# A change to a kernel

A Trainium2 kernel in raw Bass. Each change is traced through the code before it is run; then its result is given, and at the end why.

## The inputs

From the reference program:

~~~python
D_MODEL = 2048
BATCH = 1
SEQ = 256
DEPTH = 2
DEC_BATCH = 8
DEC_SEQ = 1
PAST_LEN = 256
PAGE_SIZE = 128
N_EVEN = (DEPTH + 1) // 2
N_ODD = DEPTH // 2
BLOCK = 128
SB_HEADS = 8
SB_HEAD_DIM = D_MODEL // 16
SB_W = SB_HEADS * SB_HEAD_DIM
SB_BIAS_INIT = -6.0
RET_HEADS = 8
RET_DK = D_MODEL // 16
RET_DV = 2 * RET_DK
RET_QK_W = RET_HEADS * RET_DK
RET_V_W = RET_HEADS * RET_DV
RET_ROPE_BASE = 10000.0
AB_IN = 3 * SB_W + 2 * RET_QK_W + 2 * RET_V_W
AB_OUT = SB_W + RET_V_W
SSM_EXPAND = 2
SSM_D_INNER = SSM_EXPAND * D_MODEL
SSM_HEAD_DIM = 64
SSM_HEADS = SSM_D_INNER // SSM_HEAD_DIM
SSM_GROUPS = 8
SSM_HPG = SSM_HEADS // SSM_GROUPS
SSM_D_STATE = 128
SSM_CONV = 4
SSM_CONV_DIM = SSM_D_INNER + 2 * SSM_GROUPS * SSM_D_STATE
SSM_IN = SSM_D_INNER + SSM_CONV_DIM + SSM_HEADS
D_FF = 11 * D_MODEL // 4
FFN_CONV = 3
LN_EPS = 1e-5
NORM_EPS = 1e-5
DN_ALPHA = (2 * DEPTH) ** 0.25
DN_BETA = (8 * DEPTH) ** -0.25
~~~

The reference program's inputs, by name, type and shape:

~~~text
x_prompt: float32 [1, 256, 2048]
x_sample: float32 [8, 1, 2048]
cache_k: float32 [1, 20, 128, 8, 128]
cache_v: float32 [1, 20, 128, 8, 128]
page_table: int32 [8, 2]
state_ret: float32 [1, 8, 8, 128, 256]
state_ssm: float32 [1, 8, 64, 64, 128]
state_ssm_conv: float32 [1, 8, 3, 6144]
state_ffn_conv: float32 [2, 8, 2, 11264]
ln1_g: float32 [2, 2048]
ln1_b: float32 [2, 2048]
ln2_g: float32 [2, 2048]
ln2_b: float32 [2, 2048]
w_in_ab: float32 [1, 2048, 9216]
w_out_ab: float32 [1, 3072, 2048]
sb_bias: float32 [1, 8]
w_in_ssd: float32 [1, 2048, 10304]
conv_w_ssd: float32 [1, 4, 6144]
conv_b_ssd: float32 [1, 6144]
dt_bias: float32 [1, 64]
a_log: float32 [1, 64]
d_skip: float32 [1, 64]
norm_w_ssd: float32 [1, 4096]
w_out_ssd: float32 [1, 4096, 2048]
w_up: float32 [2, 2048, 11264]
conv_w_ffn: float32 [2, 3, 11264]
conv_b_ffn: float32 [2, 11264]
w_down: float32 [2, 5632, 2048]
~~~

## The kernel

This version passes the check below. Parts that the changes do not touch are left out, as marked.

~~~python
from contextlib import ExitStack
import math
import numpy as np
import concourse.bass as bass
from concourse import mybir
F32 = mybir.dt.float32
F32R = mybir.dt.float32r
I32 = mybir.dt.int32
ALU = mybir.AluOpType
ACT = mybir.ActivationFunctionType
AX = mybir.AxisListType
P = 128
D = 2048
SEQ = 256
NB = 8
T = SEQ + NB
KT = D // P
H = 8
# ... lines 19 to 25 left out
SSM_IN = 2 * D
XST = SSM_IN // P
G = 8
CT = XST + 2 * G
NH = 64
HD = 64
ALPHA = float((2 * DEPTH) ** 0.25)
EPS = 1e-5
SCALE = float(128 ** -0.5)
GAMMA = [1.0 - 2.0 ** (-5.0 - h) for h in range(H)]
QA, VR, KA, VA, QR, KR = 0, 8, 24, 32, 40, 48
AB_TILES = 56
BM, CM, XS = 0, 8, 16
CK = 4
CN = 4
CW = CK * CN * P
NRAW = 6
# ... lines 43 to 76 left out
        for _ in range(ph.iters):
# ... lines 78 to 88 left out
            last[s] = n
        return out
    return {ph.name: ph for ph in phases}, phases, c, uses, previous(raw), previous(hi)
PHASES, ORDER, CHUNKS, USES, RAW_PREV, HI_PREV = plan()
CONST = {}
def const_layout():
# ... lines 95 to 101 stand in the diff
CONST_W = const_layout()
def constants():
    c = np.zeros((P, CONST_W), np.float32)
    def put(name, a):
        c[:, CONST[name][0]:CONST[name][1]] = a
    j = np.arange(P)
    put("ident", np.eye(P))
    put("ones", np.ones((P, P)))
    put("upper", (j[:, None] >= j[None, :]))
    rot = np.zeros((P, P))
    for m in range(64):
        rot[m + 64, m] = -1.0
        rot[m, m + 64] = 1.0
    put("rot", rot)
# ... lines 116 to 122 stand in the diff
    inv = (np.float32(10000.0) ** (-np.linspace(0.0, 1.0, half, dtype=np.float32))).astype(np.float32)
    pos = np.concatenate([np.arange(SEQ), np.full(NB, PAST)]).astype(np.float32)
    ang = (pos[None, :] * inv[:, None]).astype(np.float32)
    cos, sin = np.cos(ang, dtype=np.float32), np.sin(ang, dtype=np.float32)
    cos, sin = np.concatenate([cos, cos]), np.concatenate([sin, sin])
    put("cosq", cos)
    put("sinq", sin)
    put("cosk", cos * np.float32(SCALE))
    put("sink", sin * np.float32(SCALE))
# ... lines 132 to 136 left out
def param_layout():
    at = 0
    for name, width in (("lng", 4 * KT), ("lnb", 4 * KT), ("sbias", H), ("fcw", DEPTH * 3 * 2 * FT),
                        ("fcb", DEPTH * 2 * FT), ("scw", 4 * CT), ("scb", CT), ("dskip", XST),
                        ("normw", XST), ("dtb", 1), ("alog", 1)):
# ... lines 142 to 144 left out
PARAM_W = param_layout()
OUT_SHAPES = {
    "y": (P, KT, T), "kv": (P, 2 * H, T), "retp": (P, H, 256), "rets": (NB, P, H * 256),
    "ssmp": (P, XST, P), "ssms": (NB, P, SSM_IN),
    "sconv": (P, CT, 11), "sconv_old": (P, CT, 2, NB), "fconv": (DEPTH, P, 2 * FT, 10),
# ... lines 150 to 168 stand in the diff
    def sb(name, shape, dt=F32):
        return ctx.enter_context(nc.sbuf_tensor(name, shape, dt))
    def sem(name):
        return ctx.enter_context(nc.semaphore(name))
    with ctx:
        NHB = 3
        NRB = 5
        with nc.sbuf_tensor("lo", [P, NRAW, CW], F32R) as lo:
            pass
# ... lines 178 to 183 stand in the diff
        pj = sb("pj", [P, AB_TILES * T])
        hi = sb("hi", [P, NHI, CW], F32R)
# ... lines 186 to 191 stand in the diff
        lsum = sb("lsum", [P, T])
        pages_sb = sb("pages", [1, NB * NPG], I32)
        x = x_[:, :].rearrange("p (t n) -> p t n", n=T)
        pt = pj[:, :].rearrange("p (t n) -> p t n", n=T)
        ident, ones = cons[:, 0:P], cons[:, P:2 * P]
        eps_col, one_col = small[:, 0:1], small[:, 1:2]
        def par_of(name):
            return par[:, PARAM[name][0]:PARAM[name][1]]
        lng = par_of("lng").rearrange("p (l t) -> p l t", t=KT)
# ... lines 201 to 205 left out
        def carve(tensor, at, *shape):
            n = int(np.prod(shape))
            v = tensor[:, at:at + n]
            if len(shape) == 2:
                v = v.rearrange("p (a b) -> p a b", a=shape[0])
            elif len(shape) == 3:
                v = v.rearrange("p (a b c) -> p a b c", a=shape[0], b=shape[1])
            return v, at + n
        fst, at = carve(pj, FT * T, 2 * FT, 2, NB)
        fsum, at = carve(pj, at, 2 * FT, NB)
        fnew, at = carve(pj, at, 2 * FT, 10)
        sst, at = carve(pj, CT * T, CT, 3, NB)
        ssum, at = carve(pj, at, CT, NB)
        snew, at = carve(pj, at, CT, 11)
        ftmp = stage[:, :, :].rearrange("p a b -> p (a b)")[:, 0:2 * FT * NB].rearrange("p (a b) -> p a b", b=NB)
        stmp = stage[:, :, :].rearrange("p a b -> p (a b)")[:, 0:CT * NB].rearrange("p (a b) -> p a b", b=NB)
        acc = [ctx.enter_context(nc.psum_tensor(f"acc{n}", [P, 512], F32)) for n in range(4)]
        aux = [ctx.enter_context(nc.psum_tensor(f"aux{n}", [P, 512], F32)) for n in range(4)]
        banks = [aux, acc]
        at = 0
        upper, at = carve(work, at, P)
        rot, at = carve(work, at, P)
        mask, at = carve(work, at, 384)
        cap, at = carve(work, at, 384)
        trig, at = carve(work, at, 4, T)
        decay, at = carve(work, at, H, 384)
        tend, at = carve(work, at, H, 2)
# ... lines 233 to 237 left out
        for _ in range(2):
# ... lines 239 to 244 left out
        for _ in range(2):
# ... lines 246 to 252 left out
        for _ in range(NPB):
            v, at = carve(work, at, H, P)
            page.append(v)
        retp, _ = carve(pj, KA * T, H, 256)
        assert at <= 3 * KT * T, (at, 3 * KT * T)
        at = att0
        s0buf = []
        for _ in range(NRB):
            v, at = carve(work, at, H // 2, 256)
            s0buf.append(v)
        vts, at = carve(work, at, 2048)
        assert at <= 3 * KT * T
        kts, _ = carve(work, c1 - c0 - H * 2 - H * 384, 1024)
        ktm = [carve(work, c1 - c0 - H * 2 - H * 384 + 1024 * (1 + n), 1024)[0] for n in range(2)]
        silg = pt[:, KA:KA + 2 * H, :]
# ... lines 268 to 276 stand in the diff
        wendT, at = carve(work, at, SEQ)
        nctok, at = carve(work, at, 2, NH)
        dtok, at = carve(work, at, 2, NH)
        wend, at = carve(work, at, 2, NH)
        dts, at = carve(work, at, NH)
        cds, at = carve(work, at, NH)
        cdbc, at = carve(work, at, NB, NH)
# ... lines 284 to 289 stand in the diff
        xw0, at = carve(work, at, 2, 512)
        cbm = [cbm0, carve(stage_, 384, 384)[0]]
# ... lines 292 to 298 stand in the diff
            esb.append(v)
        wsb = []
        for _ in range(NW):
            v, at = carve(work, at, 384)
            wsb.append(v)
# ... lines 304 to 313 stand in the diff
            hbuf.append(v)
        assert at <= 3 * KT * T, at
        lsq = pt[:, 0:KT, :]
        lrt = pt[:, KT, :]
        conv_silu0 = {0: 0, "ssd": FT // 2, 1: FT // 2 + CT // CN}
        tap0 = {0: 0, "ssd": 2 * FT, 1: 2 * FT + 2 * CT}
# ... lines 320 to 323 left out
        def row_of(n, rows):
            return ident[0:rows, n:n + 1].to_broadcast([rows, P])
# ... lines 326 to 331 left out
        R = {n: sem(n) for n in SIGNALS}
# ... lines 333 to 335 left out
        def load_chunk(eng, ph, i, j):
# ... lines 337 to 340 left out
            src = d["w"][c] if isinstance(c, int) else d["w"][bass.ds(c, 1)].rearrange("a p f -> (a p) f")
# ... lines 342 to 377 left out
        def split_loop(eng, ph, split, src, evac, first=0, end=None, led=0):
# ... lines 379 to 428 left out
        def _(sp):
# ... lines 430 to 438 left out
        def _(pool):
# ... lines 440 to 490 left out
            def ffn(layer):
                pool.wait_ge(used, PHASES[f"up{layer}"].chunk0)
                if layer == 0:
                    pool.wait_ge(R["kv_out"], 16)
                else:
                    pool.wait_ge(R["sconv_out"], 32)
                pool.dma_start(fst, d["fst"][layer]).then_inc(R["ffn_state_in"], 16)
                up = PHASES[f"up{layer}"]
                pool.wait_ge(drained, 4 * (up.panel0 + up.iters * up.panels) + 4)
                pool.wait_ge(R["ffn_state_in"], 16 * (layer + 1))
                pool.dma_start(d["fconv"][layer], fnew).then_inc(R["ffn_out"], 16)
                pool.dma_start(d["fconv_old"][layer], fst[:, :, 1, :]).then_inc(R["ffn_out"], 16)
            ffn(0)
            pool.wait_ge(R["ffn_out"], 32)
            pool.wait_ge(used, PHASES["dt"].chunk0)
            pool.dma_start(sst, d["sst"]).then_inc(R["sconv_in"], 16)
            pool.wait_ge(R["ln_a"], 2 * (KT // 2))
            pool.wait_ge(R["ln_d"], 2 * (KT // 2))
            pool.dma_start(d["xsave"], x_[:, :]).then_inc(R["x_out"], 16)
            for n in range(8):
                pool.wait_ge(drained, 4 * (PHASES["ssd"].panel0 + 12 + n) + 8)
                pool.wait_ge(R["gate_in"], 16)
                pool.dma_start(d["gate"][:, 4 * n:4 * n + 4, :], stage[:, :, :]).then_inc(R["gate_out"], 16)
            pool.wait_ge(R["sconv_in"], 16)
            pool.dma_start(d["sconv"], snew).then_inc(R["sconv_out"], 16)
            pool.dma_start(d["sconv_old"], sst[:, :, 1:3, :]).then_inc(R["sconv_out"], 16)
# ... lines 517 to 523 stand in the diff
                    pool.wait_ge(R["ss_y"], u - NHB + 1)
                    pool.wait_ge(R[f"ss_out{u % NHB}"], 16 * (u // NHB))
                pool.dma_start(hbuf[u % NHB], d["ssm0"][b][:, half * 2048:half * 2048 + 2048])\
                    .then_inc(R[f"ss_in{u % NHB}"], 16)
            units = 2 * NB
            state_load(0)
# ... lines 530 to 540 stand in the diff
                pool.dma_start(d["ssms"][b][:, half * 2048:half * 2048 + 2048], hbuf[u % NHB])\
# ... lines 542 to 548 stand in the diff
                    pool.wait_ge(R["g_z"], g)
                pool.dma_start(zg, d["gate"][:, 4 * g:4 * g + 4, :]).then_inc(R["z_in"], 16)
                pool.wait_ge(R["g_stc"], g + 1)
                pool.dma_start(d["ssmp"][:, 4 * g:4 * g + 4, :], hst).then_inc(R["g_out"], 16)
            pool.wait_ge(R["g_n"], XST)
            pool.wait_ge(R["g_out"], 16 * G)
            pool.dma_start(x_[:, :], d["xsave"]).then_inc(R["x_back"], 16)
            ffn(1)
            pool.wait_ge(R["ln_a"], 4 * (KT // 2))
            pool.wait_ge(R["ln_d"], 4 * (KT // 2))
            pool.dma_start(d["y"], x_[:, :]).then_inc(R["y_out"], 16)
            pool.wait_ge(R["y_out"], 16)
            pool.wait_ge(R["ffn_out"], 64)
            pool.wait_ge(R["rt_out"], 16)
            pool.wait_ge(R["kv_out"], 16)
        @block.scalar
        def _(act):
            a = act.activation
            def apart(eng):
                eng.wait_ge(R["consts_in"], 48)
            def copy_tiles(eng, ph, i, pb, q):
                for n in range(CN):
# ... lines 571 to 574 left out
                    a(dst, acc[n][:, 0:T], ACT.Copy).then_inc(drained, 1)
# ... lines 576 to 583 left out
            def conv_base(w, bias, dst, silu):
# ... lines 585 to 611 left out
            def sb_values(h):
                bk = banks[h % 2]
# ... lines 614 to 641 left out
            for t in range(H + 1):
                if t < H:
                    h, bk = t, banks[t % 2]
# ... lines 645 to 648 left out
                    for c in range(2):
                        ins = a(ktw[h % 2][:, c, :], bk[1][:, c * P:c * P + P], ACT.Identity,
                                scale=tend[:, h, c:c + 1])
# ... lines 652 to 662 left out
            for q in range(2):
                ins = a(kts[0:NB, q * 512:q * 512 + 512], aux[q][0:NB, :], ACT.Copy)
# ... lines 665 to 699 left out
                    eng.wait_ge(R["ffn_tile"], q + (layer * (FT // 2) + 1))
# ... lines 701 to 703 left out
                act.wait_ge(R["ffn_tile"], (layer + 1) * (FT // 2) + 1)
                split_loop(act, down, split_hi, pt, no_evac)
            act.wait_ge(R["rn_a"], H)
            act.wait_ge(R["sb_ycopy"], H + 1)
# ... lines 708 to 714 left out
            a(dtraw[:, :], acc[0][0:NH, 0:T], ACT.Identity, bias=par_of("dtb")[0:NH, :]).then_inc(drained, 4)
# ... lines 716 to 718 left out
            def xbc_silu(q):
                v = pt[:, q * CN:q * CN + CN, :] if isinstance(q, int) else pt[:, bass.ds(q * CN, CN), :]
                a(v, v, ACT.Silu).then_inc(R["conv_silu"], 1)
            act.wait_ge(R["ssd_sum"], 5)
            split_loop(act, PHASES["ssd"], split_hi, None, conv_base(scw[:, 3, :], scb, xbc_tile, xbc_silu), 0, 6,
                       led=LOOK)
            split_loop(act, PHASES["ssd"], split_hi, None, gate_tiles(4), 6, 10)
            act.wait_ge(R["dt_c"], 1)
            a(dte[0:NH, :], dte[0:NH, :], ACT.Exp).then_inc(R["dt_a"], 1)
            act.wait_ge(R["dt_a"], 1)
            a(dte[0:NH, :], dte[0:NH, :], ACT.Ln, bias=one_col[0:NH, :]).then_inc(R["dt_a"], 1)
            a(acol[0:NH, :], par_of("alog")[0:NH, :], ACT.Exp).then_inc(R["dt_a"], 1)
# ... lines 731 to 754 stand in the diff
            norm(2, True, lead[2])
            ffn(1)
            norm(3, False)
        @block.vector
        def _(dve):
            tt, ts, stt = dve.tensor_tensor, dve.tensor_scalar, dve.scalar_tensor_tensor
            def no_evac(eng, ph, i, pb, q):
                pass
            def residual(l):
                def evac(eng, ph, i, pb, q):
                    for n in range(CN):
# ... lines 766 to 768 left out
                        stt(v, v, ALPHA, acc[n][:, 0:T], ALU.mult, ALU.add).then_inc(drained, 1)
                    for n in range(CN):
                        eng.wait_ge(drained, i.at(4 * ph.panels, 4 * (ph.panel0 + pb) + 4 + n + 1))
                        eng.wait_ge(R["ln_sum"], q * CN + (17 * l + n + 1))
                        t = q * CN + n
                        v = x[:, t, :] if isinstance(t, int) else x[:, bass.ds(t, 1), :].rearrange("p a n -> p (a n)")
                        tt(lsum[:, :], lsum[:, :], v, ALU.add).then_inc(R["ln_sum"], 1)
                return evac
            def clear_sum(l):
                if l:
                    dve.wait_ge(R["ln_var"], l)
                dve.memset(lsum[:, :], 0.0).then_inc(R["ln_sum"], 1)
            def taps(w, sums, new, tap0, conv0, dst, width, after):
                def evac(eng, ph, i, pb, q):
                    for n in range(CN):
# ... lines 784 to 792 left out
                        for k in range(1, width):
                            if k > 1:
                                eng.wait_ge(R["conv_tap"], q * (CN * (width - 2)) + (tap + k - 1))
                            ins = stt(y[:, k:SEQ], h[:, 0:SEQ - k], one(w[:, width - 1 - k, :]), y[:, k:SEQ],
# ... lines 797 to 800 left out
            dve.memset(small[:, 7:8], 1.0).then_inc(R["ffn_tile"], 1)
# ... lines 802 to 816 left out
                tt(tile, tile, cos, ALU.mult).then_inc(R["rot_c"], 1)
                dve.wait_ge(R["rot_m"], m + 1)
                dve.wait_ge(R["rot_c"], m + 1)
                tt(tile, tile, t, ALU.add).then_inc(R["rot_done"], 1)
            dve.wait_ge(R["rot_done"], 2 * H)
            def sb_neg(h, n=384):
                zs, e, _ = temps[h % 2]
# ... lines 824 to 834 left out
            def sb_arg(h, n=384):
                zs, e, _ = (v[:, 0:n] for v in temps[h % 2])
# ... lines 837 to 870 left out
                    dve.tensor_copy(retp[:, h, :], banks[h % 2][0][:, 0:256]).then_inc(R["rt_stc"], 1)
            dve.wait_ge(R["page_used"], 2 * NB * NPG)
            part = temps[1][0][:, 0:NB * H]
            dve.tensor_copy(part, acc[3][:, NB * H:2 * NB * H]).then_inc(R["sb_part"], 1)
# ... lines 875 to 917 left out
                dve.tensor_reduce(lsum[:, :], by_token(lsq), AX.X, ALU.add).then_inc(R["ln_sqsum"], 1)
# ... lines 919 to 944 left out
                    tt(v, stage[:, 0:2, :], stage[:, 2:4, :], ALU.mult).then_inc(R["ffn_tile"], 1)
# ... lines 946 to 948 left out
                dve.wait_ge(R["ffn_tile"], (layer + 1) * (FT // 2) + 1)
# ... lines 950 to 960 left out
            tt(ssum, sst[:, :, 0, :], wb(0), ALU.mult).then_inc(R["ssd_sum"], 1)
            for k in (1, 2):
                tt(stmp, sst[:, :, k, :], wb(k), ALU.mult).then_inc(R["ssd_sum"], 1)
                dve.wait_ge(R["ssd_sum"], 2 * k)
                tt(ssum, ssum, stmp, ALU.add).then_inc(R["ssd_sum"], 1)
                dve.wait_ge(R["ssd_sum"], 2 * k + 1)
# ... lines 967 to 975 left out
            dve.wait_ge(R["x_out"], 16)
            dve.wait_ge(drained, 4 * PHASES["out_ssd"].panel0 + 4)
            r = dtraw[:, :]
            stt(dte[0:NH, :], r, -1.0, r, ALU.mult, ALU.min).then_inc(R["dt_c"], 1)
            dve.wait_ge(R["dt_a"], 3)
            stt(dtT[0:NH, :], r, 0.0, dte[0:NH, :], ALU.max, ALU.add).then_inc(R["dt_c"], 1)
            dve.wait_ge(R["dt_c"], 2)
            ts(dA[0:NH, :], dtT[0:NH, :], acol[0:NH, :], -1.0, ALU.mult, ALU.mult).then_inc(R["dt_c"], 1)
            dve.wait_ge(R["dt_c"], 3)
            dve.tensor_tensor_scan(cumT[0:NH, :], one_col[0:NH, :].to_broadcast([NH, SEQ]), dA[0:NH, 0:SEQ], 0.0,
# ... lines 986 to 991 stand in the diff
            dve.tensor_copy(flat(dtok), aux[0][:, 2 * NH:4 * NH])
            dve.tensor_copy(flat(wend), aux[0][:, 4 * NH:6 * NH])
            dve.tensor_copy(dts[0:NB, :], aux[1][0:NB, 0:NH])
            dve.tensor_copy(cds[0:NB, :], aux[1][0:NB, NH:2 * NH]).then_inc(R["dt_c"], 1)
# ... lines 996 to 1009 stand in the diff
                    stt(v, acc[g % 4][:, :], pt[:, BM + g, SEQ + b:SEQ + b + 1], v, ALU.mult, ALU.add)\
                        .then_inc(R["ss_n"], 1)
            dve.wait_ge(R["ss_y"], 2 * NB)
            xs_s = pt[:, XS:XS + XST, SEQ:T]
            tt(xs_s, xs_s, par_of("dskip").unsqueeze(2).to_broadcast([P, XST, NB]), ALU.mult).then_inc(R["ss_yd"], 1)
# ... lines 1015 to 1069 stand in the diff
            split_loop(dve, PHASES["out_ssd"], split_lo, pt[:, XS:XS + XST, :], residual(2))
            norm(2, True, lead[2])
            ffn(1)
            norm(3, False)
        @block.tensor
        def _(pe):
            mm = pe.matmul
            def turn(out, src):
                k = src.shape[0]
                return pe.transpose(out, src, ident[0:k, 0:k])
            pe.wait_ge(R["consts_in"], 48)
            pe.wait_ge(R["x_lo"], 1)
            products(pe, PHASES["ab"])
            pe.wait_ge(drained, 4 * PHASES["out_ab"].panel0 + 4)
            pe.wait_ge(R["att_in"], 16)
            for m in range(2 * H):
                if m >= 4:
                    pe.wait_ge(R["rot_m"], m - 3)
                mm(aux[m % 4][:, 0:T], rot, pt[:, QR + m, :], start=True, stop=True).then_inc(R["rot_p"], 1)
            def sb_scores(h):
                bk = banks[h % 2]
                k, q = pt[:, KA + h, :], pt[:, QA + h, :]
                if h >= 2:
                    pe.wait_ge(R["sbz_s"], h - 1)
                mm(bk[0][:, 0:256], k[:, 0:P], q[:, 0:SEQ], start=True, stop=True)
                mm(bk[0][:, 256:384], k[:, P:SEQ], q[:, P:SEQ], start=True, stop=True).then_inc(R["sbz"], 1)
            def sb_turn(h):
                bk, v = banks[h % 2], pt[:, VA + h, :]
# ... lines 1098 to 1101 left out
            def sb_sum(h):
                bk, lf = banks[h % 2], temps[h % 2][2]
# ... lines 1104 to 1108 left out
            def sb_out(h):
                bk, w, v = banks[h % 2], temps[h % 2][1], vtok[h % 2][:, 0, :]
# ... lines 1111 to 1147 left out
            def ret_scores(h):
                bk = banks[h % 2]
# ... lines 1150 to 1160 left out
            def ret_out(h):
                bk, w, v, k = banks[h % 2], temps[h % 2][2], vtok[h % 2], ktw[h % 2]
# ... lines 1163 to 1246 left out
            pe.wait_ge(R["x_lo"], 3)
# ... lines 1248 to 1258 left out
            pe.wait_ge(R["dt_c"], 5)
# ... lines 1260 to 1263 left out
            turn(aux[1][0:NB, 0:NH], dtT[0:NH, SEQ:T])
            turn(aux[1][0:NB, NH:2 * NH], cdT[0:NH, :]).then_inc(R["sm_t"], 1)
            pe.wait_ge(R["dt_c"], 7)
            for b in range(NB):
                m = mm(aux[2][:, b * NH:b * NH + NH], row_of(b, NB), cds[0:NB, :], start=True, stop=True)
            m.then_inc(R["cd_p"], 1)
            for q in range(G):
                if q >= 4:
                    pe.wait_ge(R["ss_x"], q - 3)
# ... lines 1273 to 1284 stand in the diff
                u = 2 * b + g // 4
                pe.wait_ge(R["ss_n"], n + 1)
                for t in range(4):
                    c = (4 * g + t) * NB + b
                    o = (g % 4) * 512 + t * P
                    m = mm(aux[3][:, c:c + 1], hbuf[u % NHB][:, o:o + P], pt[:, CM + g, SEQ + b:SEQ + b + 1],
                           start=True, stop=True)
                if g % 4 == 3:
                    m.then_inc(R["ss_y"], 1)
            for n in range(NB * G + 3):
                if n < NB * G:
                    spread(n)
# ... lines 1297 to 1352 stand in the diff
            products(pe, PHASES["up1"])
            products(pe, PHASES["down1"])
            norm(3)
def feature_major(a, axis=-1):
    a = np.moveaxis(np.asarray(a), axis, 0)
# ... lines 1358 to 1362 left out
def kernel(**inputs):
# ... lines 1364 to 1389 left out
    def put(name, a, rows=P):
        param[0:rows, PARAM[name][0]:PARAM[name][1]] = a.reshape(rows, -1)
# ... lines 1392 to 1423 left out
    d["gate"] = nc.dram_tensor("gate", (P, XST, T), F32, kind="Internal").ap()
# ... lines 1425 to 1453 left out
    return tuple(np.ascontiguousarray(a) for a in out)
~~~

## The check

Each version is built for the chip and then run in the instruction-level simulator with its race detector on. The run must end, and the outputs must be finite and agree with the reference within bounds. A version can fail by a data race, a semaphore race, a deadlock, NaN or inf, wrong values, a read of memory that it has not written, or a refusal by the build. The simulator fills memory that was never written with NaN and refuses most reads of bytes that still belong to an earlier tile.

## Change 1, to the kernel above

~~~diff
--- before.py
+++ after.py
@@ -95,7 +95,7 @@
     at = 0
     for name, width in (("ident", P), ("ones", P), ("upper", P), ("rot", P), ("mask", 384), ("cap", 384),
                         ("cosq", T), ("sinq", T), ("cosk", T), ("sink", T), ("decay", H * 384),
-                        ("tend", 2 * H), ("mask2", 384), ("pick", 15)):
+                        ("tend", 2 * H), ("sel", 2 * P + NH + NB), ("pick", 15)):
         CONST[name] = (at, at + width)
         at += width
     return at
@@ -116,7 +116,10 @@
     key = np.concatenate([np.tile(j[:, None], (1, 256)), np.tile(j[:, None] + 128, (1, 128))], 1)
     query = np.concatenate([np.arange(256), np.arange(128, 256)])[None, :]
     put("mask", key < query)
-    put("mask2", key <= query)
+    part = np.where(j[:, None] <= j[None, :], 0.0, -1e30)
+    by_head = j[:, None] % NH == np.arange(NH)[None, :]
+    by_sample = (j[:, None] < 64) & (j[:, None] % 32 == np.arange(NB)[None, :])
+    put("sel", np.concatenate([part, np.eye(P), by_head, by_sample], 1))
     put("pick", np.tile(np.arange(15) == 7, (P, 1)))
     put("cap", np.where(key < query, 0.0, -1e30))
     half = 64
@@ -150,19 +153,20 @@
     "fconv_old": (DEPTH, P, 2 * FT, NB),
 }
 SIGNALS = (
-    "att_in", "cd_p", "cd_ready", "consts_in", "conv_base", "conv_silu", "conv_tap", "dt_a", "dt_c", "ffn_out",
-    "ffn_state_in", "ffn_sum", "ffn_tile", "g_arg", "g_bc", "g_bt", "g_btc", "g_cb", "g_cbm", "g_e", "g_inv",
-    "g_n", "g_out", "g_sq", "g_sqrt", "g_ss", "g_ssc", "g_st", "g_stc", "g_w", "g_x", "g_xt", "g_yd", "g_yh",
-    "g_z", "gate_in", "gate_out", "kv_out", "ln_a", "ln_cen", "ln_d", "ln_mean", "ln_norm", "ln_rstd", "ln_sq",
-    "ln_sqrt", "ln_sqsum", "ln_sum", "ln_var", "mask_in", "page_in0", "page_in1", "page_in2", "page_used",
-    "pages_in", "rn_a", "rn_b", "rn_bc", "rn_inv", "rn_sq", "rn_sqrt", "rn_sum", "rot_c", "rot_done", "rot_m",
-    "rot_p", "rs_in0", "rs_in1", "rs_in2", "rs_in3", "rs_in4", "rs_km", "rs_new", "rs_o", "rs_out0", "rs_out1",
-    "rs_out2", "rs_out3", "rs_out4", "rs_t", "rs_tc", "rs_y", "rs_yc", "rt_k", "rt_out", "rt_p", "rt_s",
-    "rt_st", "rt_stc", "rt_t", "rt_v", "rt_y", "rt_yc", "sb_L", "sb_arg", "sb_cap", "sb_e", "sb_incl", "sb_lf",
-    "sb_m", "sb_na", "sb_part", "sb_vs", "sb_vt", "sb_w", "sb_y", "sb_ycopy", "sbz", "sbz_s", "sconv_in",
-    "sconv_out", "sm_t", "small_set", "ss_h", "ss_in0", "ss_in1", "ss_in2", "ss_n", "ss_o", "ss_out0",
-    "ss_out1", "ss_out2", "ss_t", "ss_x", "ss_y", "ss_ya", "ss_yd", "ssd_sum", "x_back", "x_hi", "x_in",
-    "x_lo", "x_out", "y_out", "z_in",
+    "att_in", "cd_p", "cd_ready", "consts_in", "conv_base", "conv_silu", "conv_tap", "cum_hi", "cum_lo",
+    "dt_a", "dt_c", "ffn_out", "ffn_state_in", "ffn_sum", "ffn_tile", "g_bc", "g_bt", "g_btc", "g_cb", "g_cbm",
+    "g_e", "g_inv", "g_n", "g_out", "g_rb", "g_sq", "g_sqrt", "g_ss", "g_st", "g_stc", "g_w", "g_x", "g_xt",
+    "g_yd", "g_yh", "g_z", "gate_in", "gate_out", "kv_out", "ln_a", "ln_cen", "ln_d", "ln_mean", "ln_norm",
+    "ln_rstd", "ln_sq", "ln_sqrt", "ln_sqsum", "ln_sum", "ln_var", "page_in0", "page_in1", "page_in2",
+    "page_used", "pages_in", "rn_a", "rn_b", "rn_bc", "rn_inv", "rn_sq", "rn_sqrt", "rn_sum", "rot_c",
+    "rot_done", "rot_m", "rot_p", "rs_in0", "rs_in1", "rs_in2", "rs_in3", "rs_in4", "rs_km", "rs_new", "rs_o",
+    "rs_out0", "rs_out1", "rs_out2", "rs_out3", "rs_out4", "rs_t", "rs_tc", "rs_y", "rs_yc", "rt_k", "rt_out",
+    "rt_p", "rt_s", "rt_st", "rt_stc", "rt_t", "rt_v", "rt_y", "rt_yc", "samples_out", "sb_L", "sb_arg",
+    "sb_cap", "sb_e", "sb_incl", "sb_lf", "sb_m", "sb_na", "sb_part", "sb_vs", "sb_vt", "sb_w", "sb_y",
+    "sb_ycopy", "sbz", "sbz_s", "sconv_in", "sconv_out", "sel_in", "sel_r", "sm_t", "small_set", "ss_h",
+    "ss_in0", "ss_in1", "ss_in2", "ss_n", "ss_o", "ss_out0", "ss_out1", "ss_out2", "ss_t", "ss_x", "ss_xh",
+    "ss_xl", "ss_y", "ss_ya", "ss_yd", "ssd_sum", "x_back", "x_hi", "x_in", "x_lo", "x_out", "xd_zero",
+    "y_out", "z_in",
 )
 def build(nc, d):
     ctx = ExitStack()
@@ -178,6 +182,8 @@
         raw = sb("raw", [P, NRAW, CW])
         with nc.sbuf_tensor("work", [P, 3 * KT * T], F32) as work:
             pass
+        with nc.sbuf_tensor("workr", [P, 3 * KT * T], F32R) as workr:
+            pass
         x_ = sb("x", [P, KT * T])
         xh = sb("xh", [P, KT, T], F32R)
         xl = sb("xl", [P, KT, T], F32R)
@@ -186,6 +192,8 @@
         cons = sb("cons", [P, 2 * P])
         pick = sb("pick", [P, 15])
         par = sb("par", [P, PARAM_W])
+        with nc.sbuf_tensor("selr", [P, 2 * P + NH + NB], F32R) as selr:
+            pass
         stage = sb("stage", [P, CN, T])
         small = sb("small", [P, 8])
         dtraw = sb("dtraw", [NH, T])
@@ -268,9 +276,9 @@
         rinv, at = carve(work, KT * T, T)
         rsq, at = carve(work, at, 2, 2, T)
         at = 0
-        smask = stage[:, :, :].rearrange("p a b -> p (a b)")[:, 0:384]
         cumT, at = carve(work, at, SEQ)
         dtT, at = carve(work, at, T)
+        cumr, _ = carve(workr, at, SEQ)
         dte, at = carve(work, at, T)
         cdT, at = carve(work, at, NB)
         dA, at = carve(work, at, T)
@@ -284,6 +292,9 @@
         acol, at = carve(work, at, 1)
         ssm0 = at
         stage_ = stage[:, :, :].rearrange("p a b -> p (a b)")
+        sel = stage_[:, 0:2 * P + NH + NB]
+        block_cap, identr = selr[:, 0:P], selr[:, P:2 * P]
+        by_head, by_sample = selr[:, 2 * P:2 * P + NH], selr[:, 2 * P + NH:2 * P + NH + NB]
         cbm0, at = carve(work, at, 384)
         btok0, at = carve(work, at, 2, P)
         xdt0, at = carve(work, at, 2, 512)
@@ -292,7 +303,7 @@
         btok = [btok0, carve(stage_, 768, 2, P)[0]]
         xdt = [xdt0, carve(pj, CT * T, 2, 512)[0]]
         xw = [xw0, carve(pj, CT * T + 1024, 2, 512)[0]]
-        NE, NW = 2, 2
+        NE, NW = 4, 3
         esb = []
         for _ in range(NE):
             v, at = carve(work, at, 384)
@@ -304,10 +315,11 @@
         hst, at = carve(work, at, 4, P)
         zg, at = carve(work, at, 4, T)
         gsq, at = carve(work, at, 4, T)
-        gsum, at = carve(work, at, G, T)
+        ginv, at = carve(work, at, T)
         assert at <= 3 * KT * T, at
         at = ssm0
-        xds, at = carve(work, at, SSM_IN)
+        xdr, at = carve(workr, at, SSM_IN)
+        xtmp = [carve(pj, CT * T + 512 * n, 512)[0] for n in range(2)]
         hbuf = []
         for _ in range(NHB):
             v, at = carve(work, at, SSM_IN // 2)
@@ -517,7 +529,8 @@
             pool.wait_ge(used, PHASES["out_ssd"].chunk0)
             pool.wait_ge(R["x_out"], 16)
             pool.wait_ge(R["gate_out"], 16 * 12)
-            pool.dma_start(smask, d["const"][:, CONST["mask2"][0]:CONST["mask2"][1]]).then_inc(R["mask_in"], 16)
+            pool.dma_start(sel, d["const"][:, CONST["sel"][0]:CONST["sel"][1]]).then_inc(R["sel_in"], 16)
+            pool.memset(xdr[0:32, :].bitcast(F32), 0.0).then_inc(R["xd_zero"], 1)
             def state_load(u):
                 b, half = u // 2, u % 2
                 if u >= NHB:
@@ -530,11 +543,6 @@
             state_load(1)
             for u in range(units):
                 b, half = u // 2, u % 2
-                pool.wait_ge(R[f"ss_in{u % NHB}"], 16 * (u // NHB + 1))
-                pool.wait_ge(R["cd_ready"], 1)
-                hv = hbuf[u % NHB].rearrange("p (h q) -> p h q", q=HD)
-                f = cdbc[:, b, 32 * half:32 * half + 32].unsqueeze(2).to_broadcast([P, 32, HD])
-                pool.tensor_tensor(hv, hv, f, ALU.mult).then_inc(R["ss_h"], 1)
                 if u + 2 < units:
                     state_load(u + 2)
                 pool.wait_ge(R["ss_n"], 4 * (u + 1))
@@ -542,7 +550,7 @@
                     .then_inc(R[f"ss_out{u % NHB}"], 16)
             for s in range(NHB):
                 pool.wait_ge(R[f"ss_out{s}"], 16 * ((units - s + NHB - 1) // NHB))
-            pool.wait_ge(R["ss_ya"], 1)
+            pool.memset(small[0:1, 7:8], 1.0).then_inc(R["samples_out"], 1)
             pool.wait_ge(R["gate_out"], 16 * 12)
             for g in range(G):
                 if g >= 1:
@@ -731,24 +739,57 @@
             act.wait_ge(R["dt_c"], 4)
             a(wendT[0:NH, :], cumT[0:NH, :], ACT.Exp, bias=cumT[0:NH, SEQ - 1:SEQ], scale=-1.0).then_inc(R["dt_a"], 1)
             a(cdT[0:NH, :], dA[0:NH, SEQ:T], ACT.Exp).then_inc(R["dt_a"], 1)
+            a(cumr[0:NH, :], cumT[0:NH, :], ACT.Copy).then_inc(R["cum_hi"], 1)
+            act.wait_ge(R["sel_in"], 16)
+            a(selr[:, :], sel, ACT.Copy).then_inc(R["sel_r"], 1)
+            for q in range(G):
+                act.wait_ge(R["ss_x"], q + 1)
+                if q == 0:
+                    act.wait_ge(R["xd_zero"], 1)
+                a(xdr[0:NB, q * 512:q * 512 + 512], xtmp[q % 2][0:NB, :], ACT.Copy).then_inc(R["ss_xh"], 1)
+            def group_bc(g):
+                act.wait_ge(R["g_bt"], g + 1)
+                if g >= 2:
+                    act.wait_ge(R["g_st"], g - 1)
+                a(btok[g % 2], acc[0][:, 0:256].rearrange("p (c s) -> p c s", c=2), ACT.Copy).then_inc(R["g_btc"], 1)
+                act.wait_ge(R["g_cb"], g + 1)
+                if g >= 2:
+                    act.wait_ge(R["g_w"], 8 * (g - 1))
+                a(cbm[g % 2], aux[0][:, 0:384], ACT.Copy).then_inc(R["g_cbm"], 1)
             def head_decay(n):
-                act.wait_ge(R["g_arg"], n + 1)
-                a(esb[n % 2], esb[n % 2], ACT.Exp).then_inc(R["g_e"], 1)
-            for g in range(G):
-                act.wait_ge(R["g_bt"], g + 1)
-                if g == 0:
-                    act.wait_ge(R["z_in"], 16)
-                a(btok[0], aux[1][:, 0:256].rearrange("p (c s) -> p c s", c=2), ACT.Copy).then_inc(R["g_btc"], 1)
-                for k in range(8):
-                    head_decay(8 * g + k)
+                bk, e = acc[1 + n % 3], esb[n % NE]
+                act.wait_ge(R["g_bc"], n + 1)
+                if n >= NE:
+                    act.wait_ge(R["g_w"], n - NE + 1)
+                a(e[:, 0:256], bk[:, 0:256], ACT.Exp, bias=nctok[:, 0, n:n + 1])
+                a(e[:, 256:384], bk[:, 256:384], ACT.Exp, bias=nctok[:, 1, n:n + 1]).then_inc(R["g_e"], 1)
+            def group_squares(g):
+                act.wait_ge(R["g_z"], g + 1)
+                if g >= 1:
+                    act.wait_ge(R["g_ss"], g)
+                a(gsq, pt[:, XS + 4 * g:XS + 4 * g + 4, :], ACT.Square).then_inc(R["g_sq"], 1)
+            def group_state(g):
                 act.wait_ge(R["g_st"], g + 1)
                 if g >= 1:
                     act.wait_ge(R["g_out"], 16 * g)
                 a(hst, aux[0][:, :].rearrange("p (t s) -> p t s", t=4), ACT.Copy).then_inc(R["g_stc"], 1)
-                act.wait_ge(R["g_z"], g + 1)
-                a(gsq, pt[:, XS + 4 * g:XS + 4 * g + 4, :], ACT.Square).then_inc(R["g_sq"], 1)
-            act.wait_ge(R["g_ssc"], G)
-            a(gsum, gsum, ACT.Sqrt).then_inc(R["g_sqrt"], 1)
+            act.wait_ge(R["samples_out"], 1)
+            act.wait_ge(R["ss_ya"], 1)
+            group_bc(0)
+            for g in range(G):
+                for k in range(8):
+                    head_decay(8 * g + k)
+                    if k == 3 and g >= 1:
+                        group_squares(g - 1)
+                    if k == 4 and g >= 1:
+                        group_state(g - 1)
+                    if k == 5 and g + 1 < G:
+                        group_bc(g + 1)
+            group_state(G - 1)
+            group_squares(G - 1)
+            act.wait_ge(R["g_ss"], G)
+            a(ginv[0:G, :], aux[1][0:G, 0:T], ACT.Sqrt, bias=eps_col[0:G, :], scale=1.0 / 512)\
+                .then_inc(R["g_sqrt"], 1)
             act.wait_ge(R["g_n"], XST)
             act.wait_ge(R["g_out"], 16 * G)
             split_loop(act, PHASES["out_ssd"], split_hi, pt[:, XS:XS + XST, :], no_evac)
@@ -986,6 +1027,8 @@
                                    ALU.mult, ALU.add).then_inc(R["dt_c"], 1)
             dve.wait_ge(R["dt_a"], 5)
             tt(wendT[0:NH, :], wendT[0:NH, :], dtT[0:NH, 0:SEQ], ALU.mult).then_inc(R["dt_c"], 1)
+            dve.wait_ge(R["cum_hi"], 1)
+            tt(cumr[NH:2 * NH, :], cumT[0:NH, :], cumr[0:NH, :].bitcast(F32), ALU.subtract).then_inc(R["cum_lo"], 1)
             dve.wait_ge(R["sm_t"], 1)
             flat = (lambda v: v.rearrange("p c h -> p (c h)"))
             ts(flat(nctok), aux[0][:, 0:2 * NH], -1.0, None, ALU.mult).then_inc(R["dt_c"], 1)
@@ -996,14 +1039,35 @@
             dve.wait_ge(R["cd_p"], 1)
             dve.tensor_copy(cdbc.rearrange("p b h -> p (b h)"), aux[2][:, :]).then_inc(R["cd_ready"], 1)
             dve.wait_ge(R["dt_c"], 7)
-            for q in range(G):
-                dve.wait_ge(R["ss_t"], q + 1)
-                tt(xds[0:NB, q * 512:q * 512 + 512].rearrange("p (h e) -> p h e", e=HD),
-                   dts[0:NB, 8 * q:8 * q + 8].unsqueeze(2).to_broadcast([NB, 8, HD]),
-                   acc[q % 4][0:NB, :].rearrange("p (h e) -> p h e", e=HD), ALU.mult).then_inc(R["ss_x"], 1)
+            dve.wait_ge(R["sconv_out"], 32)
+            dve.wait_ge(R["xd_zero"], 1)
+            def low_part(q):
+                dve.wait_ge(R["ss_xh"], q + 1)
+                o = slice(q * 512, q * 512 + 512)
+                tt(xdr[32:32 + NB, o], xtmp[q % 2][0:NB, :], xdr[0:NB, o].bitcast(F32), ALU.subtract)\
+                    .then_inc(R["ss_xl"], 1)
+            for q in range(G + 1):
+                if q < G:
+                    dve.wait_ge(R["ss_t"], q + 1)
+                    if q >= 2:
+                        dve.wait_ge(R["ss_xl"], q - 1)
+                    tt(xtmp[q % 2][0:NB, :].rearrange("p (h e) -> p h e", e=HD),
+                       dts[0:NB, 8 * q:8 * q + 8].unsqueeze(2).to_broadcast([NB, 8, HD]),
+                       acc[q % 4][0:NB, :].rearrange("p (h e) -> p h e", e=HD), ALU.mult).then_inc(R["ss_x"], 1)
+                if q >= 1:
+                    low_part(q - 1)
+            def decay_state(u):
+                b, half = u // 2, u % 2
+                dve.wait_ge(R[f"ss_in{u % NHB}"], 16 * (u // NHB + 1))
+                hv = hbuf[u % NHB].rearrange("p (h q) -> p h q", q=HD)
+                f = cdbc[:, b, 32 * half:32 * half + 32].unsqueeze(2).to_broadcast([P, 32, HD])
+                tt(hv, hv, f, ALU.mult).then_inc(R["ss_h"], 1)
+            dve.wait_ge(R["cd_ready"], 1)
             for b in range(NB):
                 for g in range(G):
                     u = 2 * b + g // 4
+                    if g % 4 == 0:
+                        decay_state(u)
                     dve.wait_ge(R["ss_o"], G * b + g + 1)
                     dve.wait_ge(R["ss_h"], u + 1)
                     v = hbuf[u % NHB][:, (g % 4) * 512:(g % 4) * 512 + 512]
@@ -1015,55 +1079,54 @@
             dve.wait_ge(R["ss_yd"], 1)
             tt(xs_s, xs_s, aux[3][:, 0:XST * NB].rearrange("p (t b) -> p t b", b=NB), ALU.add).then_inc(R["ss_ya"], 1)
             dskip, normw = par_of("dskip"), par_of("normw")
-            dve.wait_ge(R["mask_in"], 16)
-            dve.wait_ge(R["z_in"], 16)
+            dve.wait_ge(R["samples_out"], 1)
+            def inputs(g, c):
+                dve.wait_ge(R["g_xt"], 2 * g + c + 1)
+                if g >= 2:
+                    dve.wait_ge(R["g_yh"], 8 * (g - 1))
+                    dve.wait_ge(R["g_st"], g - 1)
+                src = acc[0][:, :].rearrange("p (h e) -> p h e", e=HD)
+                for o, f in ((xdt[g % 2], dtok), (xw[g % 2], wend)):
+                    ins = tt(o[:, c, :].rearrange("p (h e) -> p h e", e=HD),
+                             f[:, c, 8 * g:8 * g + 8].unsqueeze(2).to_broadcast([P, 8, HD]), src, ALU.mult)
+                ins.then_inc(R["g_x"], 1)
+            def weights(n):
+                dve.wait_ge(R["g_e"], n + 1)
+                dve.wait_ge(R["g_cbm"], n // 8 + 1)
+                if n >= NW:
+                    dve.wait_ge(R["g_yh"], n - NW + 1)
+                tt(wsb[n % NW], esb[n % NE], cbm[(n // 8) % 2], ALU.mult).then_inc(R["g_w"], 1)
             def pair_out(n):
                 dve.wait_ge(R["g_yh"], 2 * n + 2)
                 v = pt[:, XS + n, 0:SEQ]
                 stt(v, v, dskip[:, n:n + 1], aux[2 + n % 2][:, 0:SEQ], ALU.mult, ALU.add).then_inc(R["g_yd"], 1)
-            def exponent(n):
-                dve.wait_ge(R["g_bc"], n // 2 + 1)
-                if n >= 2:
-                    dve.wait_ge(R["g_w"], n - 1)
-                bk, o, e = acc[2 + (n // 2) % 2], (n % 2) * 256, esb[n % 2]
-                ts(e[:, 0:256], bk[:, o:o + 256], nctok[:, 0, n:n + 1], 0.0, ALU.add, ALU.min)
-                ts(e[:, 256:384], bk[:, o + 128:o + 256], nctok[:, 1, n:n + 1], 0.0, ALU.add, ALU.min)\
-                    .then_inc(R["g_arg"], 1)
-            for g in range(G):
-                dve.wait_ge(R["g_cb"], g + 1)
-                tt(cbm[0], smask, aux[0][:, 0:384], ALU.mult).then_inc(R["g_cbm"], 1)
-                for c in range(2):
-                    dve.wait_ge(R["g_xt"], 2 * g + c + 1)
-                    src = acc[c][:, :].rearrange("p (h e) -> p h e", e=HD)
-                    for o, f in ((xdt[0], dtok), (xw[0], wend)):
-                        ins = tt(o[:, c, :].rearrange("p (h e) -> p h e", e=HD),
-                                 f[:, c, 8 * g:8 * g + 8].unsqueeze(2).to_broadcast([P, 8, HD]), src, ALU.mult)
-                ins.then_inc(R["g_x"], 1)
-                dve.wait_ge(R["g_cbm"], g + 1)
-                exponent(8 * g)
-                for k in range(8):
-                    n = 8 * g + k
-                    if k < 7:
-                        exponent(n + 1)
-                    dve.wait_ge(R["g_e"], n + 1)
-                    if n >= 2:
-                        dve.wait_ge(R["g_yh"], n - 1)
-                    tt(wsb[n % 2], esb[n % 2], cbm[0], ALU.mult).then_inc(R["g_w"], 1)
-                    if k % 2 == 1 and k >= 3:
-                        pair_out(n // 2 - 1)
-                pair_out(4 * g + 3)
+            def gate(g):
                 dve.wait_ge(R["z_in"], 16 * (g + 1))
                 dve.wait_ge(R["g_yd"], 4 * g + 4)
                 v = pt[:, XS + 4 * g:XS + 4 * g + 4, :]
                 tt(v, v, zg, ALU.mult).then_inc(R["g_z"], 1)
-                dve.wait_ge(R["g_ss"], g + 1)
-                ts(gsum[:, g, :], aux[1][:, 0:T], 1.0 / 512, EPS, ALU.mult, ALU.add).then_inc(R["g_ssc"], 1)
+            inputs(0, 0)
+            inputs(0, 1)
+            for g in range(G):
+                for k in range(8):
+                    n = 8 * g + k
+                    weights(n)
+                    if k % 2 and n >= 3:
+                        pair_out(n // 2 - 1)
+                    if k == 1 and g >= 1:
+                        gate(g - 1)
+                    if k == 6 and g + 1 < G:
+                        inputs(g + 1, 0)
+                    if k == 7 and g + 1 < G:
+                        inputs(g + 1, 1)
+            pair_out(4 * G - 1)
+            gate(G - 1)
             dve.wait_ge(R["g_sqrt"], 1)
-            dve.reciprocal(gsum, gsum).then_inc(R["g_inv"], 1)
-            dve.wait_ge(R["g_inv"], 1)
+            dve.reciprocal(ginv[0:G, :], ginv[0:G, :]).then_inc(R["g_inv"], 1)
             for t in range(XST):
+                dve.wait_ge(R["g_rb"], t // 4 + 1)
                 v = pt[:, XS + t, :]
-                stt(v, v, normw[:, t:t + 1], gsum[:, t // 4, :], ALU.mult, ALU.mult).then_inc(R["g_n"], 1)
+                stt(v, v, normw[:, t:t + 1], acc[(t // 4) % 4][:, 0:T], ALU.mult, ALU.mult).then_inc(R["g_n"], 1)
             dve.wait_ge(R["g_n"], XST)
             dve.wait_ge(R["x_back"], 32)
             clear_sum(2)
@@ -1273,12 +1336,14 @@
                 for t in range(4):
                     m = turn(acc[q % 4][0:NB, t * P:t * P + P], pt[:, XS + 4 * q + t, SEQ:T])
                 m.then_inc(R["ss_t"], 1)
-            pe.wait_ge(R["ss_x"], G)
+            pe.wait_ge(R["ss_xl"], G)
+            pe.wait_ge(R["sel_r"], 1)
             def spread(n):
                 b, g = n // G, n % G
                 if n >= 4:
                     pe.wait_ge(R["ss_n"], n - 3)
-                mm(acc[g % 4][:, :], row_of(b, NB), xds[0:NB, g * 512:g * 512 + 512], start=True, stop=True)\
+                mm(acc[g % 4][:, :], by_sample[0:40, b:b + 1].to_broadcast([40, P]),
+                   xdr[0:40, g * 512:g * 512 + 512], start=True, stop=True)\
                     .then_inc(R["ss_o"], 1)
             def read_state(n):
                 b, g = n // G, n % G
@@ -1297,56 +1362,92 @@
                 if n >= 3:
                     read_state(n - 3)
             pe.wait_ge(R["ss_ya"], 1)
-            for g in range(G):
+            pe.wait_ge(R["cum_lo"], 1)
+            def group_cb(g):
                 bm, cm = pt[:, BM + g, :], pt[:, CM + g, :]
-                if g >= 1:
-                    pe.wait_ge(R["g_stc"], g)
+                if g == 1:
+                    pe.wait_ge(R["g_cbm"], 1)
+                if g >= 2:
+                    pe.wait_ge(R["g_stc"], g - 1)
                 mm(aux[0][:, 0:256], bm[:, 0:P], cm[:, 0:SEQ], start=True, stop=True)
                 mm(aux[0][:, 256:384], bm[:, P:SEQ], cm[:, P:SEQ], start=True, stop=True).then_inc(R["g_cb"], 1)
+            def group_b(g):
                 if g >= 1:
-                    pe.wait_ge(R["g_ssc"], g)
+                    pe.wait_ge(R["g_x"], 2 * g)
                 for c in range(2):
-                    m = turn(aux[1][:, c * P:c * P + P], bm[:, c * P:c * P + P])
+                    m = turn(acc[0][:, c * P:c * P + P], pt[:, BM + g, c * P:c * P + P])
                 m.then_inc(R["g_bt"], 1)
-                for c in range(2):
-                    for t in range(4):
-                        m = turn(acc[c][:, t * P:t * P + P], pt[:, XS + 4 * g + t, c * P:c * P + P])
-                    m.then_inc(R["g_xt"], 1)
-                def decays(q):
-                    n = 4 * g + q
-                    if n >= 2:
-                        pe.wait_ge(R["g_arg"], 2 * (n - 1))
-                    for k in range(2):
-                        m = mm(acc[2 + n % 2][:, k * 256:k * 256 + 256], row_of(2 * n + k, NH), cumT[0:NH, :],
-                               start=True, stop=True)
-                    m.then_inc(R["g_bc"], 1)
-                decays(0)
-                for q in range(4):
-                    if q < 3:
-                        decays(q + 1)
-                    n = 4 * g + q
-                    if n >= 2:
-                        pe.wait_ge(R["g_yd"], n - 1)
-                    if q == 0:
-                        pe.wait_ge(R["g_x"], g + 1)
-                    for k in range(2):
-                        h = 2 * n + k
-                        pe.wait_ge(R["g_w"], h + 1)
-                        o = (2 * q + k) * HD
-                        y = aux[2 + n % 2][k * HD:k * HD + HD, :]
-                        mm(y[:, 0:SEQ], xdt[0][:, 0, o:o + HD], wsb[h % 2][:, 0:SEQ], start=True, stop=False)
-                        m = mm(y[:, P:SEQ], xdt[0][:, 1, o:o + HD], wsb[h % 2][:, 256:384], start=False, stop=True)
-                        m.then_inc(R["g_yh"], 1)
+            def group_x(g, c):
                 pe.wait_ge(R["g_btc"], g + 1)
+                if c:
+                    pe.wait_ge(R["g_x"], 2 * g + 1)
+                for t in range(4):
+                    m = turn(acc[0][:, t * P:t * P + P], pt[:, XS + 4 * g + t, c * P:c * P + P])
+                m.then_inc(R["g_xt"], 1)
+            def decays(n):
+                bk, s = acc[1 + n % 3], by_head[:, n:n + 1].to_broadcast([P, P])
+                if n >= 3:
+                    pe.wait_ge(R["g_e"], n - 2)
+                mm(bk[:, 0:256], s, cumr[:, :], start=True, stop=False)
+                mm(bk[:, 256:384], s, cumr[:, P:SEQ], start=True, stop=False)
+                mm(bk[:, 0:P], identr, block_cap, start=False, stop=True)
+                mm(bk[:, 256:384], identr, block_cap, start=False, stop=True).then_inc(R["g_bc"], 1)
+            def head_out(n):
+                g, p, k = n // 8, n // 2, n % 2
+                if p >= 2 and k == 0:
+                    pe.wait_ge(R["g_yd"], p - 1)
+                if n % 8 == 0:
+                    pe.wait_ge(R["g_x"], 2 * g + 2)
+                pe.wait_ge(R["g_w"], n + 1)
+                o, w = (n % 8) * HD, wsb[n % NW]
+                y = aux[2 + p % 2][k * HD:k * HD + HD, :]
+                mm(y[:, 0:SEQ], xdt[g % 2][:, 0, o:o + HD], w[:, 0:SEQ], start=True, stop=False)
+                mm(y[:, P:SEQ], xdt[g % 2][:, 1, o:o + HD], w[:, 256:384], start=False, stop=True)\
+                    .then_inc(R["g_yh"], 1)
+            def group_state(g):
+                pe.wait_ge(R["g_cbm"], min(g + 2, G))
                 for t in range(4):
                     o = slice(t * P, t * P + P)
-                    mm(aux[0][:, o], xw[0][:, 0, o], btok[0][:, 0, :], start=True, stop=False)
-                    m = mm(aux[0][:, o], xw[0][:, 1, o], btok[0][:, 1, :], start=False, stop=True)
+                    mm(aux[0][:, o], xw[g % 2][:, 0, o], btok[g % 2][:, 0, :], start=True, stop=False)
+                    m = mm(aux[0][:, o], xw[g % 2][:, 1, o], btok[g % 2][:, 1, :], start=False, stop=True)
                 m.then_inc(R["g_st"], 1)
+            def group_sum(g):
                 pe.wait_ge(R["g_sq"], g + 1)
                 for t in range(4):
-                    m = mm(aux[1][:, 0:T], ones, gsq[:, t, :], start=t == 0, stop=t == 3)
+                    m = mm(aux[1][0:G, 0:T], pick[:, 7 - g:15 - g], gsq[:, t, :],
+                           start=g == 0 and t == 0, stop=g == G - 1 and t == 3)
                 m.then_inc(R["g_ss"], 1)
+            group_b(0)
+            group_cb(0)
+            group_x(0, 0)
+            group_x(0, 1)
+            for n in range(3):
+                decays(n)
+            for g in range(G):
+                for k in range(8):
+                    n = 8 * g + k
+                    if n + 3 < NH:
+                        decays(n + 3)
+                    head_out(n)
+                    if k == 1 and g >= 1:
+                        group_state(g - 1)
+                    if k == 2 and g + 1 < G:
+                        group_b(g + 1)
+                        group_cb(g + 1)
+                    if k == 3 and g >= 1:
+                        group_sum(g - 1)
+                    if k == 3 and g + 1 < G:
+                        group_x(g + 1, 0)
+                    if k == 5 and g + 1 < G:
+                        group_x(g + 1, 1)
+            pe.wait_ge(R["g_stc"], G - 1)
+            group_state(G - 1)
+            group_sum(G - 1)
+            pe.wait_ge(R["g_inv"], 1)
+            for g in range(G):
+                if g >= 4:
+                    pe.wait_ge(R["g_n"], 4 * (g - 3))
+                mm(acc[g % 4][:, 0:T], row_of(g, G), ginv[0:G, :], start=True, stop=True).then_inc(R["g_rb"], 1)
             products(pe, PHASES["out_ssd"])
             norm(2)
             pe.wait_ge(R["x_lo"], 4)
~~~

### Trace

1. Hunks in order.
 - Const layout: "mask2" (384) becomes "sel" (256+64+8 = 328), filled with part, eye, by_head, by_sample.
 - SIGNALS: adds cum_hi, cum_lo, g_rb, samples_out, sel_in, sel_r, ss_xh, ss_xl, xd_zero; drops g_arg, g_ssc, mask_in.
 - New aliases: workr over work (x, xh, xl) and selr over stage. cumr, xdr, xtmp and ginv are new; NE=4, NW=3.
 - Pool: sel load, memset of xdr; the state scaling and the ss_ya wait go; samples_out is added.
 - ACT: f32r copies, group_bc, head_decay with bias, squares and states interleaved.
 - DVE: low parts, decay_state, double-buffered inputs, weights, gate.
 - PE: K=40 spread, banks acc[1..3] for decays, acc[0] for turns, aux[0] for cb/state, aux[1][0:8] for sums.

2. Layout of `sel`. The parts are 128+128+64+8 = 328, matching the entry. In stage, selr takes columns 0..328, cbm[1] 384..768, btok[1] 768..1024, all inside 1056. ACT converts in place after `sel_in`, and PE waits `sel_r`. No overlap.

3. cumr. `at` is 256+264 = 520, so cumr occupies 520..776, the columns of dte. dte is last read for dtT (second dt_c). ACT writes cumr after `act.wait_ge(R["dt_c"], 4)`, so that read is finished. DVE writes rows 64..127 after cum_hi, and PE waits cum_lo. The inputs both start at partition 0.

4. xdr. Is anything in 2337..6433 still live at the memset? Pool has waited `used` for all chunks before out_ssd, and x_out. Those are the waits the hbuf loads stand behind too. Rows 0:32 are zeroed, ACT writes 0:8 after xd_zero, and DVE writes 32:40. The K=40 matmul reads rows 0..39, all written. by_sample picks rows b and 32+b only.

5. xtmp, two slots. q=0 and q=1 are free after `sconv_out` 32. q=2 waits ss_xl 1, which stands behind ss_xh 1, so both readers of slot 0 are done. q=7 waits ss_xl 6. PE's wait ss_xl 8 covers ss_x 8, so spread(0..3) may overwrite acc[0..3].

6. State scaling on DVE. decay_state(u) waits ss_in of the slot at 16*(u//3+1). state_load(3) waits ss_y 1 and ss_out0 16. The stt waits `ss_h` u+1. The order holds for u=0, 7 and 15.

7. Decays. The first matmul clears the bank's bits, so columns 256:384 are overwritten by the second, and the two cap matmuls then add. This fits the rule in the Trainium skill's page "PSUM — Partial Sum Buffer" that a clear covers the whole 2 KiB bank. decays(3) on acc[1] waits g_e 1. Exp of about -1e30 gives 0, so the old min is not needed for masked entries, and kept entries have a non-positive exponent up to rounding.

8. Group loop, is there a cycle? For g=1:
 - At k=2 PE waits g_stc 1 in group_cb(2). ACT reaches group_state(0) after head_decay(12), whose decays(12) PE issued at n=9.
 - ACT's squares(0) at k=3 need g_z 1, given by DVE gate(0) after weights(9).
 - PE's group_x(2,1) at k=5 needs g_x 5, from inputs(2,0) after weights(14). That needs g_e 15 from decays(14), issued at n=11, and g_yh 12, already issued.
 No cycle appears. At the end group_state(7) waits g_stc 7 and g_cbm 8, both reachable.

9. Slot reuse there. inputs(2,·) wait g_yh 8 and g_st 1, covering xdt[0] and xw[0]. group_bc(2) waits g_st 1 and g_w 8. wsb n waits g_yh n-2, and esb n waits g_w n-3. These cover the previous users.

10. Removed waits on Pool. The line `pool.wait_ge(R["ss_ya"], 1)` is gone, and a one-element memset raising samples_out stands there. Before the first `pool.dma_start(zg, ...)`, Pool now has the ss_out waits, gate_out, and for g=0 no further wait. What bytes does zg share with the sample stage? Offsets from ssm0: cbm0 384, btok0 640, xdt0 1664, xw0 2688, esb 4224, wsb 5376, hst 5888; zg is 5888..6944. In the other carving xdr is 0..4096, hbuf[0] 4096..6144, hbuf[1] 6144..8192. So zg covers columns 1792..2047 of hbuf[0] and 800 columns of hbuf[1].

11. Who uses hbuf[0] last? Unit 15, with 15 % 3 = 0. read_state(63) has g=7, so o = 3*512 + t*128, and t=2 and t=3 read columns 1792..2047, exactly zg's first 256 columns. It waits only `pe.wait_ge(R["ss_n"], 64)` and reports through ss_y 16.

12. Does any chain place that read before the zg DMA? Pool's highest ss_y wait is in state_load(15): 15-3+1 = 13. The ssms DMA of unit 15 waits ss_n 64, and its completion (ss_out0 = 96) says only that DVE's update was copied out. PE's read and this DMA both branch from ss_n 64. ss_y 16 is consumed by DVE and leads through ss_yd to ss_ya, on which ACT and PE stand; Pool no longer does. The DMA can therefore write hbuf[0] while PE reads it, with no ordering. In time the ssms receipt probably comes after the matmuls, but that is delay and not a semaphore.

13. Remaining places. hst is written by ACT after samples_out and ss_ya. DVE's inputs follow its own ss_ya production and samples_out. xdr readers are finished by ss_n 64. group_sum accumulates rows 0..7 of aux[1] with one start at g=0 and no other writer of that bank in between. g_rb banks acc[0..3] are refilled for g>=4 after g_n 4*(g-3). These hold.

14. Weighing: one unordered pair was found, the z load for g=0 against PE's read_state(63) on hbuf[0] columns 1792..2047. It exists on every schedule as a missing order, and the race detector is expected to report it. Values would likely be right if it did not. Forecast: a data race.

Verdict before the run: it fails with a data race (chance of passing: 10 in 100).

### Result

The version failed with a data race.

~~~text
RaceCondition: Single-core race (core 0)
WRITE(work) without proper synchronization with prior op READ(work) which is PE instruction #15893, but this WRITE is only synchronized with PE instructions through #15878. The current op is SDMA packets on SWDGE queue 0 (qPoolDynamic) engines 0,1,2,3,4,5,6,7,8,9,10,11,12,13,14,15 (#125 on engine 0).
Prior Instruction I-11615 :  PE Matmult out=[dt.float32@aux3_set+247:[[512, 128], [1, 1]]] in=[dt.float32@pj_set+4223:[[14784, 128], [1, 1]], dt.float32@work_set+8225:[[12672, 128], [1, 128]]] start_tensor_calc=True stop_tensor_calc=True tile_size=(128, 128) tile_position=(0, 0) 
Current Instruction I-1564 :  PL DMACopy wait:S[gate_out]>=192 out=[dt.float32@work_set+8225:[[12672, 128], [1, 1056]]] in=[dt.float32@gate_set:[[8448, 128], [1, 1056]]] queue=qPoolDynamic mode=Copy oob_is_err=True cce_op=AluOpType.bypass single_packet=False ant_dge_precooked=False  update:S[z_in]+=16
~~~

## Trying a fix

Steps 10 to 12 found this fault. The SWDGE write at `work_set+8225`, 1056 columns, is `zg`'s first load. PE #15893 reads `hbuf[0]` from 8225 into `aux3_set+247`, the last column of `read_state(63)`. Pool is ordered only through #15878, so it needs `ss_ya` again.

~~~diff
--- before.py
+++ after.py
@@ -551,4 +551,5 @@
             for s in range(NHB):
                 pool.wait_ge(R[f"ss_out{s}"], 16 * ((units - s + NHB - 1) // NHB))
+            pool.wait_ge(R["ss_ya"], 1)
             pool.memset(small[0:1, 7:8], 1.0).then_inc(R["samples_out"], 1)
             pool.wait_ge(R["gate_out"], 16 * 12)
~~~

`ss_ya` follows `ss_yd`, which follows `ss_y` 16, so every `read_state` matmul is finished before Pool issues a `zg` load. DVE raises `ss_ya` before it waits for `samples_out`, so the wait closes no cycle. The risk is a second fault in the group loop, whose interleaved waits and PSUM banks were not yet fully exercised; recounting its slots and banks shows none, which favours a pass. Chance of passing: 86 in 100.

The patched version stopped with an error in the simulator.

~~~text
RuntimeError: I-11636: start=True matmul into acc1 clears the has_written bits of its PSUM bank on partitions 0-127 while an accumulation group is still open there (no stop=True yet): that group's next start=False matmul would overwrite its partial sums instead of accumulating
~~~

### A second try, on top of the first

The race is gone and a second fault it hid now shows, though 247 is t=2's column of `read_state(63)`, not its last. I-11636 starts in `acc1` while a group is open there; in this stage only change 1's `decays` uses that bank. It opens columns 0:256 with `stop=False`, adds 256:384 under the same start, and stops only 0:128 and 256:384. Two column ranges are open at once. That is the likely open group; the message names neither it nor the call. `head_out`'s pair of matmuls passed before. `group_sum` and `group_state` stop what they start. A repair must close each range before the next start; one group per 128-column block does so exactly.

~~~diff
--- before.py
+++ after.py
@@ -1390,7 +1390,8 @@
                 if n >= 3:
                     pe.wait_ge(R["g_e"], n - 2)
-                mm(bk[:, 0:256], s, cumr[:, :], start=True, stop=False)
+                mm(bk[:, 0:P], s, cumr[:, 0:P], start=True, stop=False)
+                mm(bk[:, 0:P], identr, block_cap, start=False, stop=True)
+                mm(bk[:, P:256], s, cumr[:, P:SEQ], start=True, stop=True)
                 mm(bk[:, 256:384], s, cumr[:, P:SEQ], start=True, stop=False)
-                mm(bk[:, 0:P], identr, block_cap, start=False, stop=True)
                 mm(bk[:, 256:384], identr, block_cap, start=False, stop=True).then_inc(R["g_bc"], 1)
             def head_out(n):
~~~

Each start now meets a bank whose groups are all closed. It clears bits but not data, so finished blocks keep their sums, and each cap lands on a block whose bits were just set. The last matmul still raises `g_bc`, so counts stand. The sums are the same products. What remains is that the message's own number could not be tied to a call, and that the group loop has not yet run through. Chance of passing: 77 in 100.

The patched version passed the check.

The pass confirms both edits together; the patched version was not run on a chip. They cure both faults. `ss_ya` also holds Pool for DVE's last two sample updates, where `ss_y` 16 would do, and `decays` gives up its 256-column matmul for a fifth one. False in try 2: "adds 256:384 under the same start", since that matmul has `start=True`; and "only", since the last `g_rb` loop writes `acc[1]` too.

## Why change 1 failed

Race: a write over another engine's operand needs proper synchronization with that read, in this kernel a semaphore chain from it. The rule comes from the message; the skill's overview calls unsynchronised concurrent access to one memory a real hazard. Before the change Pool's own `ss_ya` wait gave that chain, since `ss_ya` followed `ss_y` 16. A chip has the same missing order and could read gate data as state; the roughly 2 µs DMA completion probably hides it (not run).

Second fault: in the failing order `mm(bk[:, 256:384], s, cumr[:, P:SEQ], start=True, stop=False)` comes while the group on columns 0:256 has had no stop. A start clears the written-bits of the whole bank on the quadrants written, and a later matmul without it overwrites where a bit is clear. So the cap on columns 0:128 would replace the decays there, not add to them. A group that is still to be added to must be finished before the next start in its bank on the same quadrants. The old `decays` had no such matmul: each was a group of its own.

The trace in hindsight. The forecast of a data race was right, and steps 10 to 12 decided it. The offsets 5888 and 1792, the 256 shared columns of `hbuf[0]`, the `ss_y` bound 13 and the `ss_out0` value 96 all recount correctly. Step 7 is false: it counted only the first start's clear. The second start clears the bits of columns 0:256 as well, so the first cap matmul overwrites columns 0:128 and does not add. Step 14's "one unordered pair" holds, but its remark that values would likely be right falls with step 7. Try 1 carried the same miss when it found no fault in the banks, and its run stopped on a start over an open group. The patched version keeps the layouts, slot waits and group loop of steps 2 to 6, 8 and 9, so in the simulator these raise no failure; it splits and reorders the matmuls of step 7. Step 4's account of older users of the `xdr` columns partly rests on left-out phases.

To carry over. When a change removes a wait or enlarges buffers that alias an earlier stage's, recompute the overlaps and check that the first writer is ordered, directly or through a chain, after the old reader's own completion, and not only after a copy-out that merely shares its predecessor. Where groups share a PSUM bank, follow the written-bits through each start, not only the first.
